# A change to a kernel

A Trainium2 kernel in raw Bass. Each change is traced through the code before it is run; then its result is given, and at the end why.

## The inputs

From the reference program:

~~~python
D_MODEL = 2048
BATCH = 1
SEQ = 512
DEPTH = 1
CTX_LEN = 256
GRID_W = 64
D_MIX = D_MODEL
D_GDN = D_MIX // 2
D_RWKV = D_MIX - D_GDN
GDN_HEAD = 128
GDN_HEADS = D_GDN // GDN_HEAD
RWKV_HEAD = 64
RWKV_HEADS = D_RWKV // RWKV_HEAD
CONV_K = 5
CHUNK = 64
LORA_W = 96
LORA_A = 96
EPS = 1e-6
GN_EPS = 64e-5
GDN_COLS = 4 * D_GDN + 4 * GDN_HEADS
RWKV_SHIFT_COLS = 3 * D_RWKV + 2 * LORA_W + 2 * LORA_A
RWKV_COLS = RWKV_SHIFT_COLS + D_RWKV
IN_COLS = GDN_COLS + RWKV_COLS
_first_inputs = first_inputs
_narrow_inputs = first_inputs
D_MIX_2 = D_MODEL
HEAD_DIM = 64
D_ATTN = D_MIX_2 // 2
D_CONV = D_MIX_2 - D_ATTN
N_Q_HEADS = D_ATTN // HEAD_DIM
N_KV_HEADS = 4
GQA_GROUP = N_Q_HEADS // N_KV_HEADS
D_KV = N_KV_HEADS * HEAD_DIM
WINDOW = 128
BLOCK = 128
CONV_WIDTH = 31
CONV_GROUPS = D_CONV // HEAD_DIM
N_BUCKETS = 32
MAX_DISTANCE = 128
LN_EPS = 1e-5
ALPHA = (2.0 * DEPTH) ** 0.25
BETA = (8.0 * DEPTH) ** -0.25
D_IN = sum(SPLIT_SIZES)
_first_inputs_2 = second_inputs
def setup_inputs(seed=0):
    out = dict(first_inputs(seed))
    for name, value in second_inputs(seed + 1).items():
        if name != "x":
            out[name + "_2"] = value
    return out
def setup_inputs(seed=0):
    import zlib
    import numpy as np
    out = dict(_drawn_inputs(seed))
    spreads = {}
    factors = {'sinks_2': 2.88, 'conv_b_2': 8.0}
    for name, (base, spread) in spreads.items():
        noise = np.random.default_rng([zlib.crc32(name.encode()), seed]).standard_normal(out[name].shape)
        drawn = base * np.exp(spread * noise) if base else spread * noise
        out[name] = jnp.asarray(drawn.astype(out[name].dtype))
    for name, factor in factors.items():
        out[name] = (out[name] * factor).astype(out[name].dtype)
    return out
~~~

## The kernel

This version passes the check below. Parts that the changes do not touch are left out, as marked.

~~~python
import math
from contextlib import ExitStack
import concourse.bass as bass
from concourse import mybir
F32 = mybir.dt.float32
F32R = mybir.dt.float32r
ALU = mybir.AluOpType
ACT = mybir.ActivationFunctionType
AX_X = mybir.AxisListType.X
P = 128
D = 2048
KT = D // P
LAT, CTX = 512, 256
TOK = LAT + CTX
GH = 8
PAIRS = 8
# ... lines 17 to 100 left out
        S = {}
# ... lines 102 to 147 left out
def phase_mod(nc, e):
    io, hT, par, cst, gate, mod2, carve, pr = (e[k] for k in ("io", "hT", "par", "cst", "gate", "mod2", "carve", "pr"))
    S, pj, xu, tp8, ones, ident, rows = (e[k] for k in ("S", "pj", "xu", "tp8", "ones", "ident", "rows"))
# ... lines 151 to 168 left out
    with nc.Block() as block:
# ... lines 170 to 174 left out
        def _(sp):
            sp.dma_start(par[:], io["par"]).then_inc(S["a_par"], 16)
            for s in range(SLOTS):
                sp.dma_start(ada[:, s], io["w_ada"][s // 4, :, (s % 4) * SK:(s % 4 + 1) * SK]).then_inc(S[f"a_w{s}"], 16)
# ... lines 179 to 183 left out
            with sp.Fori(1, GROUPS // 2) as i:
                for s in range(SLOTS):
                    sp.wait_ge(S["a_used"], (i - 1) * SLOTS + s + 1)
                    sp.dma_start(ada[:, s], io["w_ada"][bass.ds(i * 2 + s // 4, 1), :, (s % 4) * SK:(s % 4 + 1) * SK]
# ... lines 188 to 286 left out
    io, hT, carve, S, pj, rows = (e[k] for k in ("io", "hT", "carve", "S", "pj", "rows"))
# ... lines 288 to 425 left out
G_STEPS = {6 + n: range(3 * n, 3 * n + 3) for n in range(5)}
G_TURNED, G_DONE = 6, 10
G_EARLY = 11
def delta_core(nc, e, free):
    io, S, xu, tp, pjl, pjc, ident, ones, lmask, incl, pr = (
        e[k] for k in ("io", "S", "xu", "tp", "pjl", "pjc", "ident", "ones", "lmask", "incl", "pr"))
    gc, gate_rows, ydram, ga_d, gv_d, gs_d = (e[k] for k in ("gc", "gate_rows", "ydram", "ga_d", "gv_d", "gs_d"))
    Z, LBr, LB, ZBr, ZB, tm, bmask = (free[k] for k in ("Z", "LBr", "LB", "ZBr", "ZB", "tm", "bmask"))
# ... lines 434 to 476 left out
    def delta_sync(sp):
# ... lines 478 to 494 left out
        def hops(a):
            sp.wait_ge(S["g_ltc"], 2 * a + 2)
            blocks_out(sp, e, S, "g", a, LT[a % 2], range(8))
            blocks_in(sp, e, S, "g", a, LBr, LB)
            inverse_out(sp, e, S, "g", a, ZBr, ZB)
# ... lines 500 to 512 left out
        for m in range(GH):
            if m + 2 < GH:
                sp.wait_ge(S["g_ltc"], 2 * (m + 2) + 2)
                blocks_out(sp, e, S, "g", m + 2, LT[m % 2], range(8))
                blocks_in(sp, e, S, "g", m + 2, LBr, LB)
# ... lines 518 to 524 left out
            if m + 2 < GH:
                inverse_out(sp, e, S, "g", m + 2, ZBr, ZB)
# ... lines 527 to 531 left out
    def delta_tensor(pe):
        def start(a, n):
# ... lines 534 to 543 left out
            elif n == 2:
# ... lines 545 to 548 left out
        def invert(b, n):
# ... lines 550 to 558 left out
            elif n in G_LEFT:
# ... lines 560 to 565 left out
            elif n in G_RIGHT:
# ... lines 567 to 572 left out
            elif n in (G_VALUES, G_KEYS):
# ... lines 574 to 590 left out
        def scan(m):
# ... lines 592 to 594 left out
            for j in range(UN):
# ... lines 596 to 616 left out
                if j >= 2:
                    if j > 2:
                        pe.wait_ge(S["g_o"], m * 8 + 2 * (j - 2))
                    elif m:
# ... lines 621 to 627 left out
        def rest(heads_out):
            for n in range(18):
# ... lines 630 to 633 left out
                if 1 < n:
                    if n == 2:
                        pe.wait_ge(S["r_lu"], 256)
# ... lines 637 to 643 left out
    def delta_scalar(act):
# ... lines 645 to 659 left out
        def norm(m, n):
# ... lines 661 to 663 left out
            elif n == 2:
# ... lines 665 to 679 left out
                    act.wait_ge(S["g_sa"], m * 12 + 2 * j + d + 1)
                    act.activation(SA[:, d], xu[d][:, P:2 * P], ACT.Copy).then_inc(S["g_sac"], 1)
                fill(m, 3 * j + 1)
                fill(m, 3 * j + 2)
        def rest(heads_out):
            act.wait_ge(S["g_v0"], 1)
            for n in range(18):
                if n in OUT_ACT:
                    heads_out(OUT_ACT.index(n))
                start(1, n)
                invert(0, n)
            act.wait_ge(S["r_st"], 1 + 16 * PAIRS)
            start(2, 0)
            for m in range(GH):
                scan(m)
            for n in range(3):
                norm(GH - 1, n)
        return start, rest
    def delta_vector(dve):
        n_ = [0]
        def link(ins):
            n_[0] += 1
            ins.then_inc(S["g_v"], 1)
            dve.wait_ge(S["g_v"], n_[0])
        def start(a, n):
            if n == 0:
                dve.wait_ge(S["g_lg"], a * 64 + 64)
                if a >= 3:
                    dve.wait_ge(S["g_vkc"], 4 * (a - 2))
                for d in range(2):
                    Gu = G[:, d].rearrange("p (u h t) -> p u h t", h=2, t=64)
                    for hf in range(2):
                        q = d if hf == d else 4 + d
                        dve.tensor_tensor(ET[:, d, :, 64 * hf:64 * hf + 64], Gu[:, :, hf],
                                          gc[:, a, q].unsqueeze(2).to_broadcast([P, UN, 64]), ALU.subtract)
                    end = 0 if d else P - 1
                    last = dve.tensor_tensor(tail[a % 3][:, d], G[:, d, end:TOK:P], gc[:, a, 4 + d], ALU.subtract)
                last.then_inc(S["g_d"], 1)
            elif n == 1:
                dve.wait_ge(S["g_e"], 2 * a + 2)
                for d in range(2):
                    dve.wait_ge(S["g_lt"], 2 * a + d + 1)
                    dve.tensor_tensor(LT[a % 2][:, d], tp[:, d], ET[:, d], ALU.mult).then_inc(S["g_ltc"], 1)
            elif n == 2:
                dve.wait_ge(S["g_ltc"], 2 * a + 2)
                for d in range(2):
                    link(dve.tensor_tensor(ET[:, d, 0:4], ET[:, d, 0:4], incl[d].unsqueeze(1).to_broadcast([P, 4, P]), ALU.mult))
# ... lines 727 to 741 stand in the diff
                for d in range(2):
                    dve.tensor_tensor(TT[b % 2][:, d].rearrange("p u (b j) -> p u b j", j=16), Z[:, d].unsqueeze(2).to_broadcast([P, UN, 8, 16]),
                                      bmask.unsqueeze(1).unsqueeze(3).to_broadcast([P, UN, 8, 16]), ALU.mult).then_inc(S["g_t"], 1)
            elif n in G_LEFT:
                l = G_LEFT.index(n) + 1
                s = size(l)
                for d in range(2):
                    dve.wait_ge(S["g_x"], b * NX + (l - 1) * 2 + d + 1)
                    mk = lmask(l + 3, d).rearrange("p (n b) -> p n b", b=s).unsqueeze(1).to_broadcast([P, UN, 64 // s, s])
                    dve.tensor_tensor(Xs[:, d].rearrange("p u (n b) -> p u n b", b=s), halves(tp[:, d], s, d), mk, ALU.mult).then_inc(S["g_xs"], 1)
            elif n in G_RIGHT:
                l = G_RIGHT.index(n) + 1
                s = size(l)
                for d in range(2):
                    dve.wait_ge(S["g_u"], b * NX + (l - 1) * 2 + d + 1)
                    v = halves(T[:, d], s, d)
                    dve.tensor_tensor(v, v, tp[:, d, :, 0:64].rearrange("p u (n b) -> p u n b", b=s), ALU.add).then_inc(S["g_t"], 1)
            elif n in (G_VALUES, G_KEYS):
                w = n - G_VALUES
                dve.wait_ge(S["g_vk"], 2 * b + w + 1)
                for d in range(2):
                    dst, c = (KL[b % 2][:, d], tail[b % 3][:, d]) if w else (bV[b % 2][:, d], gc[:, b, 2 + d])
                    dve.tensor_tensor(dst, tp[:, w], c.unsqueeze(2).to_broadcast([P, UN, P]), ALU.mult).then_inc(S["g_vkc"], 1)
        def norm(m, n):
            if n == 4:
                dve.wait_ge(S["g_rt"], m + 1)
                link(dve.reciprocal(nr, nr))
            elif n == 5:
                link(dve.tensor_tensor(oT, oT, nr, ALU.mult))
                if m:
                    dve.wait_ge(S["g_st"], 16 * m)
                dve.scalar_tensor_tensor(ybuf, oT, pr("gp", 1, 16 * m + 15), zs[m % 2], ALU.mult, ALU.mult).then_inc(S["g_y"], 1)
        def fill(m, n):
            if m >= 1:
                norm(m - 1, n)
            if m + 1 < GH and n < 3:
                invert(m + 1, n)
            if m + 2 < GH and n:
                start(m + 2, n)
            if m + 3 < GH and n == G_EARLY:
                start(m + 3, 0)
            if m + 1 < GH and n >= 3:
                invert(m + 1, n)
        def scan(m):
            dve.wait_ge(S["g_lc"], m * 16 + 16)
            for j in range(UN):
# ... lines 788 to 826 left out
            start(2, 0)
            dve.wait_ge(S["g_sh"], 1)
            dve.tensor_tensor(gate[:], shares[:, 0:KT], pr("b_ada", 96).rearrange("p (n s) -> p n s", s=2)[:, 32:48, 0], ALU.add)
            dve.tensor_tensor(mod2[:], shares[:, KT:64], pr("b_ada2", 48), ALU.add).then_inc(S["g_md"], 1)
            for m in range(GH):
                scan(m)
            for n in range(4, 6):
                norm(GH - 1, n)
            dve.wait_ge(S["g_md"], 1)
        return start, rest
    return delta_sync, delta_tensor, delta_scalar, delta_vector
def stream(sp, e, src, half, tiles, start=0):
    ring, w_loaded, w_used = e["ring"], e["w_loaded"], e["w_used"]
    with sp.Fori(start, tiles // 2) as i:
        for s in range(RING):
            sp.wait_ge(w_used, half + (i - 1) * RING + s + 1)
            sp.dma_start(ring[:, s], src[bass.ds(i * 2 + s // 2, 1), :, (s % 2) * HK:(s % 2 + 1) * HK]
                         .rearrange("a p k c -> p (a k) c")).then_inc(w_loaded[s], 16)
DONE = 2
def split_weights(pool, e, done, loaded, first, halves_n):
    S, ring, w_loaded, w_used = (e[k] for k in ("S", "ring", "w_loaded", "w_used"))
    hi, lo = e["parts"]
    one = e["ones"][:, 0:1].to_broadcast([P, HK * P])
    with pool.Fori(0, halves_n // RING) as i:
        for s in range(RING):
            h, l = hi[:, s % 2], lo[:, s % 2]
            w = ring[:, s].rearrange("p k c -> p (k c)")
            pool.wait_ge(w_loaded[s], loaded + 16 + i * 16)
            pool.wait_ge(S[done], DONE + first + i * RING + s - 1)
            pool.tensor_tensor(h, w, one, ALU.mult).then_inc(S[done + "h"], 1)
            pool.wait_ge(S[done + "h"], first + i * RING + s + 1)
            pool.tensor_tensor(l, w, h.bitcast(F32), ALU.subtract).then_inc(w_used, 1)
def column_tile(pe, e, done, lat, ready, each=None):
    S, high, low, w_used = (e[k] for k in ("S", "high", "low", "w_used"))
    w_high, w_low = e["parts"]
    for hf in range(2):
        pe.wait_ge(w_used, ready + hf)
        wh, wl = w_high[:, hf], w_low[:, hf]
        for k in range(HK):
            kk = hf * HK + k
            c = slice(k * P, k * P + P)
            if each:
                pe.wait_ge(S[each], kk + 1)
            ah, al = high[:, kk], low[:, kk]
            pe.matmul(lat, wh[:, c], ah, start=kk == 0, stop=False)
            pe.matmul(lat, wh[:, c], al, start=False, stop=False)
            last = pe.matmul(lat, wl[:, c], ah, start=False, stop=kk == KT - 1)
# ... lines 874 to 881 stand in the diff
    ("BT", "turn0", "next", "LC", "left1", "CT", "right1", "MB", "turn1", "left2", "MC", "right2", "turn2"))}
def blocks_out(eng, e, S, q, a, LT, of):
    for g in of:
        s, at = slice(16 * g, 16 * g + 16), 16 * g % LT.shape[3]
        eng.dma_start(e["lb_d"][:, g].rearrange("u (i j) -> i u j", j=16),
                      LT[s].rearrange("p d u t -> p (d u) t")[:, :, at:at + 16]).then_inc(S[q + "_h1"], 16)
def blocks_in(sp, e, S, q, a, LBr, LB):
    sp.wait_ge(S[q + "_h1"], 128 * a + 128)
    for d, dst in enumerate((LBr[0:48], LB[64:112])):
        sp.dma_start(dst, e["lb_d"][6 * d:6 * d + 6].rearrange("u g c -> (u g) c")).then_inc(S[q + "_h2"], 16)
def blocks_turn(dve, S, q, a, LBr, LB):
    dve.wait_ge(S[q + "_h2"], 32 * a + 32)
    dve.tensor_copy(LB[0:48], LBr[0:48, ::-1]).then_inc(S[q + "_fl"], 1)
def inverse_turn(dve, S, q, a, ZBr, ZB):
    dve.wait_ge(S[q + "_z"], (a + 1) * (STEPS + 1))
    dve.tensor_copy(ZBr[0:48], ZB[0:48, ::-1]).then_inc(S[q + "_fb"], 1)
def inverse_out(sp, e, S, q, a, ZBr, ZB):
    sp.wait_ge(S[q + "_fb"], a + 1)
    for d, z in enumerate((ZBr[0:48], ZB[64:112])):
        sp.dma_start(e["zb_d"][6 * d:6 * d + 6].rearrange("u g c -> (u g) c"), z).then_inc(S[q + "_h3"], 16)
def inverse_in(eng, e, S, q, a, Z):
    eng.wait_ge(S[q + "_h3"], 32 * a + 32)
    for k in range(4):
        eng.dma_start(Z[32 * k:32 * k + 32].rearrange("p d u j -> p (d u) j"),
                      e["zb_d"][:, 2 * k:2 * k + 2].rearrange("u g (i j) -> (g i) u j", j=16)).then_inc(S[q + "_h4"], 16)
def begin_blocks(dve, S, q, a, ZB, first):
    if not first:
        dve.wait_ge(S[q + "_h3"], 32 * a)
        dve.wait_ge(S[q + "_z"], (STEPS + 1) * a)
    dve.memset(ZB[0:112], 0.0).then_inc(S[q + "_zm"], 1)
    dve.wait_ge(S[q + "_zm"], a + 1)
    dve.memset(ZB[0:112, 0:256:17], 1.0).then_inc(S[q + "_z"], 1)
def step_blocks(dve, S, q, a, k, LB, ZB, tm):
    if k == 0:
        dve.wait_ge(S[q + "_fl"], a + 1)
    dve.wait_ge(S[q + "_z"], a * (STEPS + 1) + k + 1)
    n, w = STEPS - k, k + 1
    l, z = (v[0:112].rearrange("p (i j) -> p i j", j=16) for v in (LB, ZB))
    t = tm[0:112, 0:n * w].rearrange("p (i j) -> p i j", j=w)
# ... lines 921 to 926 stand in the diff
    s, out = r_slots(d, hh), []
    for n, c in enumerate(s):
        if n and s[n - 1] == c - 1:
            out[-1][1] += 1
        else:
            out.append([c, 1, n])
    return out
def r_lat(hh):
    return 2 if hh == 0 else 6
def half_tile(pe, e, lat, ctxp, s, hf):
    high, low, wh, wl = (e[k] for k in ("high", "low", "wh", "wl"))
    for k in range(HK):
        kk = hf * HK + k
        for n, (w, a) in enumerate(((wh, high), (wh, low), (wl, high))):
            first, final = kk == 0 and n == 0, kk == KT - 1 and n == 2
            last = pe.matmul(lat, w[:, s, k], a[:, kk, 0:LAT], start=first, stop=final)
            if ctxp is not None:
                last = pe.matmul(ctxp, w[:, s, k], a[:, kk, LAT:TOK], start=first, stop=final)
    return last
def split_high(act, e, n):
    S = e["S"]
    act.wait_ge(S[f"p_w{n % 2}"], n // 2 * 16 + 16)
    if n >= RING:
        act.wait_ge(S["p_done"], n - RING + 1)
    act.activation(e["wh"][:, n % RING], e["ring2"][:, n % 2], ACT.Copy).then_inc(S["p_hi"], 1)
def split_low(dve, e, n):
    S = e["S"]
    dve.wait_ge(S["p_hi"], n + 1)
    dve.tensor_tensor(e["wl"][:, n % RING], e["ring2"][:, n % 2], e["wh"][:, n % RING].bitcast(F32), ALU.subtract).then_inc(S["p_split"], 1)
def shifts(j, h):
    c0, c1 = j * 1024 + h * P, j * 1024 + h * P + P - 1
    return [1 + q for q in range(c0 // 864, c1 // 864 + 1)], [5 + q for q in range(c0 // 1728, c1 // 1728 + 1)]
def shift(dve, out, x, c, k, p=slice(0, P)):
    lat_o, lat_x = out[p, 0:LAT], x[p, 0:LAT]
    grid_o, grid_x = (v.rearrange("p (r w) -> p r w", w=64) for v in (lat_o, lat_x))
    if k <= 2:
        o, s = (grid_o[:, :, 1:64], grid_x[:, :, 0:63]) if k == 1 else (grid_o[:, :, 0:63], grid_x[:, :, 1:64])
    elif k <= 4:
        o, s = (lat_o[:, 64:LAT], lat_x[:, 0:LAT - 64]) if k == 3 else (lat_o[:, 0:LAT - 64], lat_x[:, 64:LAT])
    else:
        o, s = (out[p, LAT + 1:TOK], x[p, LAT:TOK - 1]) if k == 5 else (out[p, LAT:TOK - 1], x[p, LAT + 1:TOK])
    return dve.scalar_tensor_tensor(o, s, c[p, k:k + 1], o, ALU.mult, ALU.add)
OUT = [16 * sum(4 * len(r_segs(d, hh)) + 1 for hh in range(2)) for d in range(2)]
def phase_proj(nc, e):
    io, carve, S, pj, xu, tp8, blk, istk, rst, RP, pr = (
        e[k] for k in ("io", "carve", "S", "pj", "xu", "tp8", "blk", "istk", "rst", "RP", "pr"))
    C, cst, unused = (e[k] for k in ("C", "cst", "unused"))
# ... lines 974 to 1019 left out
    with nc.Block() as block:
# ... lines 1021 to 1025 left out
        def _(sp):
# ... lines 1027 to 1104 left out
            def head(h):
                t, more, after = 40 + 4 * h, h < GH - 1, h < GH - 2
# ... lines 1107 to 1110 left out
                if more:
# ... lines 1112 to 1114 left out
                if more:
# ... lines 1116 to 1220 left out
            def weights(n):
                if n < 2 * TILES:
                    split_high(act, e, n)
# ... lines 1224 to 1407 left out
        def _(dve):
# ... lines 1409 to 1413 left out
            def weights(m):
                if m < 2 * TILES:
                    split_low(dve, e, m)
# ... lines 1417 to 1487 left out
            def head(h):
                m = 16 + 8 * (PAIRS + h)
                more = h < GH - 1
                if more:
# ... lines 1492 to 1508 left out
                if more:
# ... lines 1510 to 1587 left out
def phase_rwkv(nc, e):
    io, carve, S, pj, xu, tp8, istk, RP = (
        e[k] for k in ("io", "carve", "S", "pj", "xu", "tp8", "istk", "RP"))
# ... lines 1591 to 1610 left out
    late = carve(LATE, 512)
    e["at"][0] = max(e["at"][0], at_out + 6200)
    at_kept = e["at"][0]
    Z = carve(2, UN, 16)
    LBr, LB, ZBr, ZB, tm = (carve(256) for _ in range(5))
    bmask = carve(12 + 2 * 2 * 64 + 2 * 2 * 32)
    incl64, strict64 = (bmask[:, 12 + q * 128:140 + q * 128].rearrange("p (d t) -> p d t", d=2) for q in range(2))
    rp = carve(R_NPAR)
    mean, rstd = carve(8), carve(8)
    eps = carve(1)
    arena = e["arena"]
    free = dict(Z=Z, LBr=LBr, LB=LB, ZBr=ZBr, ZB=ZB, tm=tm, bmask=bmask[:, 0:8], soon=soon, G=G, LT=delta_LT, ET=ET,
                then=arena[:, at_set:at_out], last=arena[:, at_out:at_kept])
    delta_sync, delta_tensor, delta_scalar, delta_vector = delta_core(nc, e, free)
    csk, acc = e["csk"], e["arena"][:, CORE - 16 * 512:].rearrange("p (g c) -> p g c", c=512)
    assert e["at"][0] <= CORE - 16 * 512, e["at"][0]
    group_banks = tp8[:].rearrange("p a b c -> p (a b c)").rearrange("p (s d x) -> p s d x", s=2, d=2)[:, :, :, 0:UN * 64]
    W_, SA_ = (xu[0][:, q * 128:q * 128 + 128].rearrange("p (d t) -> p d t", d=2) for q in range(2))
    DS_ = xu[1][:, 0:128].rearrange("p (d t) -> p d t", d=2)
    outs = [b[:, 0:LAT].rearrange("p (c t) -> p c t", t=64) for b in (pj[2], pj[0])]
    HEADS = (slice(0, 64), slice(64, 128))
    MERGE = 3
    NT, NX = 2 * MERGE, 2 * MERGE - 2
    SET = 64
    def bank(a, name):
        return group_banks[:, (a + R_ORDER_OF[name]) % 2].rearrange("p d (u t) -> p d u t", t=64)
    def chunk(hh, j, d):
        return R_ORDER[d][6 * hh + j]
    def slot(hh, j, d):
        return r_slots(d, hh).index(chunk(hh, j, d))
    def lmask64(level, d):
        at = 12 + 2 * 2 * 64 + ((level - 4) * 2 + d) * 32
        return bmask[:, at:at + 32]
    def load_set(eng, a, there):
        i, hh = a // 2, a % 2
        eng.dma_start(RX[hh][:].rearrange("p d u t -> p d (u t)"), rx_d[i, hh, :, :, 0:NL[hh]].rearrange("p d u t -> p d (u t)")).then_inc(there, 16)
        eng.dma_start(KX[hh][:].rearrange("p d u t -> p (d u t)"), rk_d[i, hh, 0].rearrange("p d u t -> p (d u t)")).then_inc(there, 16)
        eng.dma_start(V[hh][:].rearrange("p d u t -> p (d u t)"), rv_d[i, hh].rearrange("p d u t -> p (d u t)")).then_inc(there, 16)
        eng.dma_start(eg[hh][:].rearrange("p d u -> p (d u)"), re_d[i, hh].rearrange("p d u -> p (d u)")).then_inc(there, 16)
    def set_there(eng, a):
        if a:
            eng.wait_ge(S["r_lp"], a * SET)
        else:
            eng.wait_ge(S["r_ls"], SET)
    def outs_by(m):
        return m // 2 * 32 + (8 if m % 2 == 0 else 32)
    def states_by(m, j):
        return m // 2 * 13 + m % 2 * 6 + j + 1
    with nc.Block() as block:
        @block.gpsimd
# ... lines 1661 to 1670 stand in the diff
                for q in of:
                    dst = (KA, BX, CX)[q][a % 2]
                    sp.dma_start(dst[:].rearrange("p d u t -> p (d u t)"),
                                 rk_d[a // 2, a % 2, q].rearrange("p d u t -> p (d u t)")).then_inc(S[("r_la", "r_lc")[a % 2]], 16)
            def load_rest(i):
                sp.wait_ge(S["r_y"], 1 + i)
                sp.dma_start(bv[:], rb_d[i]).then_inc(S["r_lb"], 16)
                sp.dma_start(z[:], rz_d[i]).then_inc(S["r_lb"], 16)
            def blocks_there(a):
                sp.wait_ge(S["r_pa"], a * 2 + 2)
                blocks_out(sp, e, S, "r", a, LT[a % 2], range(4))
                blocks_in(sp, e, S, "r", a, LBr, LB)
            def blocks_back(a):
                inverse_out(sp, e, S, "r", a, ZBr, ZB)
                inverse_in(sp, e, S, "r", a, Z)
            load_a(0, (0, 1))
            sp.dma_start(bmask, io["base16"]).then_inc(S["r_b16"], 16)
            load_a(1)
            blocks_there(0)
            blocks_back(0)
            for a in range(1, 2 * PAIRS):
                blocks_there(a)
                if a + 1 < 2 * PAIRS:
                    sp.wait_ge(S["r_q"], a * 6)
                    load_a(a + 1)
                if a % 2 == 0:
                    load_rest(a // 2 - 1)
                blocks_back(a)
            load_rest(PAIRS - 1)
            delta_sync(sp)
        @block.tensor
        def _(pe):
            delta_start, delta_rest = delta_tensor(pe)
            def done(last, sem):
                for ins in last:
                    ins.then_inc(S[sem], 1)
            def products(a):
                o = bank(a - 1, "next")
                if a:
                    pe.wait_ge(S["r_pe"], a * 2 - 1)
                pe.wait_ge(S[("r_la", "r_lc")[a % 2]], a // 2 * 48 + 48)
                for d in range(2):
                    for u in range(UN):
                        last = [pe.matmul(o[hs, d, u], BX[a % 2][hs, d, u], KA[a % 2][hs, d, u], start=True, stop=True) for hs in HEADS]
                    done(last, "r_p")
            def group(a, name):
                hh, o = a % 2, bank(a, name)
# ... lines 1718 to 1720 left out
                elif name == "LC":
                    pe.wait_ge(S["r_tt"], a * NT + 2)
                elif name == "CT":
                    pe.wait_ge(S["r_pd"], a * 3 + 1)
                elif name == "MB":
# ... lines 1726 to 1735 left out
            def turn_back(a, l):
# ... lines 1737 to 1739 left out
                elif l == 0:
                    pe.wait_ge(S["r_pa"], 2)
                elif l == 2:
# ... lines 1743 to 1749 left out
            def left(a, l):
# ... lines 1751 to 1753 left out
                elif a + 1 < 2 * PAIRS:
# ... lines 1755 to 1810 left out
                                pe.matmul(O[hs, c], RX[hh][hs, d, u], St[hs, d], start=begins, stop=False, skip_group_check=True)
                            for hs in HEADS:
                                pe.matmul(O[hs, c], MC[hh][hs, d, u], V[hh][hs, d, u], start=False, stop=False, skip_group_check=True)
                    fill(3 * j)
                    pe.wait_ge(S["r_wc"], m * 6 + j + 1)
                    for d, c, u in at:
                        last = [pe.matmul(SA_[hs, d], TT[hh][hs, d, u], W[hs, d], start=True, stop=True) for hs in HEADS]
                    done(last, "r_sa")
                    fill(3 * j + 1)
                    pe.wait_ge(S["r_sac"], m * 6 + j + 1)
                    for d, c, u in at:
                        last = [pe.matmul(DS_[hs, d], BT[hh][hs, d, u], SA[j % 2][hs, d], start=False, stop=True, skip_group_check=True)
                                for hs in HEADS]
                    done(last, "r_ds")
                    for d, c, u in at:
                        if c < 8:
                            done([pe.matmul(O[hs, c], MB[hh][hs, d, u], SA[j % 2][hs, d], start=False, stop=True, skip_group_check=True)
                                  for hs in HEADS], "r_o")
                    fill(3 * j + 2)
            def heads_out(i):
                pe.wait_ge(S["r_yx"], i + 1)
                for c in range(8):
                    last = [pe.matmul(outs[i % 2][hs, c], Oc[hs, c], istk[hs], start=True, stop=True) for hs in HEADS]
                done(last, "r_yt")
            def pair(i, more, first=False):
                def fill0(n):
                    prepare(i * 2 + 1, n)
                    if n == OUT_AT and not first:
                        heads_out(i - 1)
                def fill1(n):
                    if more:
                        prepare(i * 2 + 2, n)
                    else:
                        delta_start(0, n)
                scan(i, 0, fill0)
                scan(i, 1, fill1)
            products(0)
            for n in range(18):
                prepare(0, n)
            pair(0, True, True)
            for i in range(1, PAIRS - 1):
                pair(i, True)
            pair(PAIRS - 1, False)
            delta_rest(lambda: heads_out(PAIRS - 1))
        @block.scalar
        def _(act):
            delta_start, delta_rest = delta_scalar(act)
# ... lines 1858 to 1863 stand in the diff
                    act.wait_ge(S["r_p"], a * 8 + 2 * d if a else 2 * d + 2)
                    act.activation(LT[a % 2][:, d], o[:, d], ACT.Copy).then_inc(S["r_pa"], 1)
                act.wait_ge(S["r_pa"], a * 2 + 2)
                blocks_out(act, e, S, "r", a, LT[a % 2], range(4, 8))
            def prepare(a, n):
                if n in (R_BT, R_CT):
                    dst, name = (BT, "BT") if n == R_BT else (CT, "CT")
                    act.wait_ge(S["r_p"], a * 8 + (6 if n == R_BT else 12 if a + 1 < 2 * PAIRS else 8))
                    act.activation(dst[a % 2][:], bank(a, name), ACT.Copy).then_inc(S["r_pe"], 1)
                if n in R_TURN:
                    l = R_TURN.index(n)
                    o, b = bank(a, f"turn{l}"), 8 << l
                    for d in range(2):
                        act.wait_ge(S["r_tr"], a * 2 * NT + l * 4 + 2 * d + 2)
                        t, s = (halves(TT[a % 2][:, d], b, 1 - d), halves(o[:, d], b, 1 - d)) if l else (T[:, d], o[:, d])
                        act.activation(t, s, ACT.Copy).then_inc(S["r_tt"], 1)
                if n == R_NEXT and a + 1 < 2 * PAIRS:
                    products(a + 1)
            def scan(i, hh, fill):
                m = i * 2 + hh
                for j in range(UN):
                    act.wait_ge(S["r_w"], m * 12 + 2 * j + 2)
                    if j:
                        act.wait_ge(S["r_sa"], m * 12 + 2 * j)
                    act.activation(W[:], W_, ACT.Copy, scale=-1.0).then_inc(S["r_wc"], 1)
                    if j == 0 and m + 1 < 2 * PAIRS:
# ... lines 1890 to 1895 stand in the diff
                    act.activation(osq[:].rearrange("p c t -> p (c t)"), Oc[:].rearrange("p c t -> p (c t)"), ACT.Square).then_inc(S["r_sq"], 1)
                elif n == 1:
                    act.wait_ge(S["r_vr"], i + 1)
                    act.activation(rstd[:], rstd[:], ACT.Sqrt, bias=eps[:], scale=1.0 / 64).then_inc(S["r_sd"], 1)
                elif n == 2:
                    act.wait_ge(S["r_lb"], i * 32 + 32)
                    act.activation(zs[:], z[:], ACT.Sigmoid).then_inc(S["r_zs"], 1)
                else:
                    act.wait_ge(S["r_y"], 1 + i + 1)
                    act.dma_start(ydram[i + 8], ybuf[:]).then_inc(S["r_st"], 16)
            def pair(i, more, first=False):
                def fill0(n):
                    if n in OUT_ACT and not first:
                        heads_out(i - 1, OUT_ACT.index(n))
                    prepare(i * 2 + 1, n)
                def fill1(n):
                    if more:
                        prepare(i * 2 + 2, n)
                    else:
                        delta_start(0, n)
                scan(i, 0, fill0)
                scan(i, 1, fill1)
            products(0)
            for n in range(18):
                prepare(0, n)
            pair(0, True, True)
            for i in range(1, PAIRS - 1):
                pair(i, True)
            pair(PAIRS - 1, False)
            delta_rest(lambda n: heads_out(PAIRS - 1, n))
        @block.vector
        def _(dve):
            delta_start, delta_rest = delta_vector(dve)
            n_ = [0]
            def link(ins):
                n_[0] += 1
                ins.then_inc(S["r_v"], 1)
                dve.wait_ge(S["r_v"], n_[0])
            dve.memset(eps[:], 64e-5).then_inc(S["r_v0"], 1)
            dve.memset(LB, 0.0).then_inc(S["r_v0"], 1)
            dve.wait_ge(S["r_v0"], 2)
            dve.wait_ge(S["r_b16"], 16)
            def group(a, name, n):
                hh, o = a % 2, bank(a, name)
                dve.wait_ge(S["r_q"], a * 6 + 2 * n + 2)
                dst, mask, nu = {"LC": (LC, strict64, UN), "MB": (MB, incl64, NL[hh]), "MC": (MC, incl64, NL[hh])}[name]
                dve.tensor_tensor(dst[hh][:], o[:, :, 0:nu], mask.unsqueeze(2).to_broadcast([P, 2, nu, 64]), ALU.mult).then_inc(S["r_pd"], 1)
            def spread(a):
                dve.wait_ge(S["r_h4"], 64 * a + 64)
# ... lines 1945 to 1958 stand in the diff
                for q, (at, name) in enumerate(((R_LC, "LC"), (R_MB, "MB"), (R_MC, "MC"))):
                    if n == at:
                        group(a, name, q)
                if n in R_LEFT:
                    l = R_LEFT.index(n) + 1
                    b, o = 8 << l, bank(a, f"left{l}")
                    for d in range(2):
                        dve.wait_ge(S["r_x"], a * 2 * NX + (l - 1) * 4 + 2 * d + 2)
                        mk = lmask64(l + 3, d).rearrange("p (n b) -> p n b", b=b).unsqueeze(1).to_broadcast([P, UN, 32 // b, b])
                        dve.tensor_tensor(Xs[:, d].rearrange("p u (n b) -> p u n b", b=b), halves(o[:, d], b, d), mk, ALU.mult).then_inc(S["r_xs"], 1)
                if n in R_RIGHT:
                    l = R_RIGHT.index(n) + 1
                    b, o = 8 << l, bank(a, f"right{l}")
                    for d in range(2):
                        dve.wait_ge(S["r_u"], a * 2 * NX + (l - 1) * 4 + 2 * d + 2)
                        v = halves(T[:, d], b, d)
                        dve.tensor_tensor(v, v, o[:, d, :, 0:32].rearrange("p u (n b) -> p u n b", b=b), ALU.add).then_inc(S["r_t"], 1)
            def later(m, n):
                which = 0 if m < 4 else 2
                at = sum(LATER.get(q, 0) for q in range(n))
                for k in range(at, at + LATER.get(n, 0)):
                    c, a = csk[:, 3 * k + which:3 * k + which + 1], acc[:, m]
                    dve.wait_ge(S[f"r_lw{k % LATE}"], m * (256 // LATE) + k // LATE * 16 + 16)
                    if k == 0:
                        dve.tensor_scalar(a, late[:, k % LATE], c, None, ALU.mult).then_inc(S["r_lu"], 1)
                    else:
                        dve.wait_ge(S["r_lu"], m * 16 + k)
                        dve.scalar_tensor_tensor(a, late[:, k % LATE], c, a, ALU.mult, ALU.add).then_inc(S["r_lu"], 1)
            def scan(i, hh, fill):
                m = i * 2 + hh
                egs = eg[hh][:].rearrange("p d u -> p (d u)")
                for j in range(UN):
                    u0, u1 = slot(hh, j, 0), UN + slot(hh, j, 1)
                    if j == 0:
                        set_there(dve, m)
                    fill(3 * j)
                    later(m, 3 * j)
                    dve.wait_ge(S["r_sa"], m * 12 + 2 * j + 2)
                    dve.tensor_copy(SA[j % 2][:], SA_).then_inc(S["r_sac"], 1)
                    fill(3 * j + 1)
                    later(m, 3 * j + 1)
                    dve.wait_ge(S["r_ds"], m * 12 + 2 * j + 2)
                    dve.tensor_tensor(St[:], DS_, egs[:, u0:u1 + 1:u1 - u0].unsqueeze(2).to_broadcast([P, 2, 64]), ALU.mult).then_inc(S["r_s"], 1)
                    fill(3 * j + 2)
                    later(m, 3 * j + 2)
            def heads_out(i, n):
                O, yT = outs[i % 2], outs[i % 2].rearrange("p c t -> p (c t)")
                if n == 0:
                    dve.wait_ge(S["r_o"], outs_by(2 * i + 1))
                    link(dve.tensor_copy(rp[:], RP[:, i]))
                    link(dve.tensor_reduce(mean[:], O, AX_X, ALU.add))
                    link(dve.tensor_scalar(mean[:], mean[:], 1.0 / 64, None, ALU.mult))
                    dve.tensor_tensor(Oc[:], O, mean.unsqueeze(2).to_broadcast([P, 8, 64]), ALU.subtract).then_inc(S["r_oc"], 1)
                elif n == 1:
                    dve.wait_ge(S["r_sq"], i + 1)
                    dve.tensor_reduce(rstd[:], osq[:], AX_X, ALU.add).then_inc(S["r_vr"], 1)
                elif n == 2:
                    dve.wait_ge(S["r_sd"], i + 1)
                    link(dve.reciprocal(rstd[:], rstd[:]))
                    dve.tensor_tensor(Oc[:], Oc[:], rstd.unsqueeze(2).to_broadcast([P, 8, 64]), ALU.mult).then_inc(S["r_yx"], 1)
                    dve.wait_ge(S["r_zs"], i + 1)
                    link(dve.tensor_tensor(z[:], z[:], zs[:], ALU.mult))
                else:
                    dve.wait_ge(S["r_yt"], 2 * i + 2)
                    link(dve.scalar_tensor_tensor(bv[:], yT, rp[:, R_GG:R_GG + 1], bv[:], ALU.mult, ALU.add))
                    dve.wait_ge(S["r_st"], 1 + i * 16)
                    dve.scalar_tensor_tensor(ybuf[:], bv[:], rp[:, R_GB:R_GB + 1], z[:], ALU.add, ALU.mult).then_inc(S["r_y"], 1)
            def pair(i, more, first=False):
                def fill0(n):
# ... lines 2028 to 2039 stand in the diff
                    dve.wait_ge(S["r_s"], i * 13)
                dve.memset(St[:], 0.0).then_inc(S["r_s"], 1)
# ... lines 2042 to 2051 stand in the diff
            pair(PAIRS - 1, False)
            delta_rest(lambda n: heads_out(PAIRS - 1, n))
def phase_out(nc, e):
    io, carve, S, pj, gate, mod2, pr, ones = (e[k] for k in ("io", "carve", "S", "pj", "gate", "mod2", "pr", "ones"))
    ydram, w_used, bias_rows, cst, C = e["ydram"], e["w_used"], e["bias_rows"], e["cst"], e["C"]
    xdram, x_saved, unused = e["xdram"], e["x_saved"], e["unused"]
    high, low = e["high"], e["low"]
    X = carve(KT, LAT)
    whole = carve(KT, LAT)
    sq = carve(2, LAT)
    rstd = carve(LAT)
    scl = carve(KT)
    win = carve(768)
    rel = carve(384)
    eps = carve(1)
    half = io["base_o"]
    banks = [pj[0][:, 0:LAT], e["xu"][0][:, 0:LAT]]
    kv_banks = banks + [e["xu"][1][:, 0:LAT], pj[2][:, 0:LAT]]
    ring, w_loaded = e["ring"], e["w_loaded"]
    with nc.Block() as block:
        @block.gpsimd
        def _(pool):
            pool.memset(unused[:, 0:1], 0.0).then_inc(S["o_r"], 2)
            pool.memset(unused[:, 1:2], 0.0).then_inc(S["o_done"], DONE)
            split_weights(pool, e, "o_done", loads(half), 0, 2 * KT + 8)
        @block.sync
        def _(sp):
            def weights(src, at, s):
                sp.wait_ge(w_used, at - RING + s + 1)
                sp.dma_start(ring[:, s], src[s // 2, :, s % 2 * HK:s % 2 * HK + HK]).then_inc(w_loaded[s], 16)
            weights(io["w_out"], half, 0)
            for q in range(8):
                sp.dma_start(whole[:, 2 * q:2 * q + 2], ydram[2 * q:2 * q + 2].rearrange("k p t -> p k t")).then_inc(S[f"o_y{q}"], 16)
                if q == 1:
                    weights(io["w_out"], half, 1)
            weights(io["w_out"], half, 2)
            weights(io["w_out"], half, 3)
            sp.dma_start(X[:, 0:4], io["xT"][:, 0:4]).then_inc(S["o_x"], 16)
            sp.dma_start(X[:, 4:KT], io["xT"][:, 4:KT]).then_inc(S["o_xx"], 16)
            stream(sp, e, io["w_out"], half, KT, 1)
            stream(sp, e, io["w_kv"], half + 2 * KT, 4)
            for s in range(RING):
                weights(io["w_2"], half + 2 * KT + 8, s)
        @block.scalar
        def _(act):
            act.dma_start(win[0:32], io["win"]).then_inc(S["o_w"], 16)
            for k in range(KT):
# ... lines 2099 to 2178 left out
def phase_two(nc, e):
    io, ring, carve, S, pj, xu, tp8, pr, ones, ident, mod2, out = (
        e[k] for k in ("io", "ring", "carve", "S", "pj", "xu", "tp8", "pr", "ones", "ident", "mod2", "out"))
# ... lines 2182 to 2225 left out
    with nc.Block() as block:
# ... lines 2227 to 2520 left out
        def _(dve):
# ... lines 2522 to 2552 left out
            def conv(u, a, b):
                w, x = cw[:, u], ub[u % 2]
                for o in range(a, b):
# ... lines 2556 to 2560 left out
                    elif o < 30:
# ... lines 2562 to 2673 left out
p_bs p_bv p_bz p_cs p_done p_ev p_ex p_hi p_ka p_kr p_lo p_lw p_mix p_mv p_out p_pre p_rk p_rt p_sg p_split p_sq p_ss p_th p_v p_v0 p_vc p_vs p_vt p_vx p_w0 p_w1 p_x p_zs r_b16 r_ds r_la r_lc r_lb r_ls r_lp r_m r_o r_oc r_p r_pa r_pe r_q r_s r_sa r_sac r_sd r_sq r_st r_t r_tr r_tt r_u r_v r_v0 r_vr r_w r_wc r_x r_xs r_y r_yt r_yx r_z r_zero r_zs r_lu r_lw0 r_lw1 r_lw2 r_lw3 r_h1 r_h2 r_h3 r_h4 r_fl r_fb r_zm r_pd
# ... lines 2675 to 2730 left out
def kernel(**inputs):
# ... lines 2732 to 2744 left out
    arr["w_ada"] = np.concatenate([tiles(a["w_ada"], 512), tiles(a["w_ada_2"], 512)])
# ... lines 2746 to 2809 left out
    io = {}
# ... lines 2811 to 2813 left out
        io[name] = nc.dram_tensor(f"in_{name}", v.shape, _mybir.dt.from_np(v.dtype), kind="ExternalInput").ap()
# ... lines 2815 to 2832 left out
~~~

## The check

Each version is built for the chip and then run in the instruction-level simulator with its race detector on. The run must end, and the outputs must be finite and agree with the reference within bounds. A version can fail by a data race, a semaphore race, a deadlock, NaN or inf, wrong values, a read of memory that it has not written, or a refusal by the build. The simulator fills memory that was never written with NaN and refuses most reads of bytes that still belong to an earlier tile.

## Change 1, to the kernel above

~~~diff
--- before.py
+++ after.py
@@ -727,15 +727,6 @@
                 dve.wait_ge(S["g_mt"], a + 1)
                 for d in range(2):
                     dve.tensor_tensor(MT[a % 3][:, d], tp[:, 0, 0:4], ET[:, d, 0:4], ALU.mult).then_inc(S["g_mtc"], 1)
-            elif n == 3:
-                begin_blocks(dve, S, "g", a, ZB, a == 0)
-            elif n in G_STEPS:
-                if n == G_TURNED:
-                    blocks_turn(dve, S, "g", a, LBr, LB)
-                for k in G_STEPS[n]:
-                    step_blocks(dve, S, "g", a, k, LB, ZB, tm)
-                if n == G_DONE:
-                    inverse_turn(dve, S, "g", a, ZBr, ZB)
         def invert(b, n):
             if n == 0:
                 dve.wait_ge(S["g_h4"], 64 * b + 64)
@@ -874,8 +865,7 @@
         last.then_inc(S[done], 1)
 STEPS = 15
 LATE = 4
-LATER = {0: 1, 2: 1, 3: 1, 4: 2, 5: 1, 6: 1, 8: 1, 9: 1, 13: 2, 14: 2, 15: 1, 16: 1, 17: 1}
-R_STEPS = {5: range(0, 2), 6: range(2, 4), 7: range(4, 6), 8: range(6, 8), 9: range(8, 10), 11: range(10, 13), 12: range(13, 15)}
+LATER = {0: 1, 2: 1, 3: 1, 4: 1, 5: 1, 6: 1, 7: 1, 8: 1, 9: 1, 11: 1, 12: 1, 13: 1, 14: 1, 15: 1, 16: 1, 17: 1}
 R_SPREAD, R_BT, R_NEXT, R_LC, R_CT, R_MB, R_MC, R_TURNED, R_DONE = 0, 0, 1, 2, 4, 6, 9, 5, 12
 R_TURN, R_LEFT, R_RIGHT = (1, 7, 11), (3, 8), (5, 10)
 R_ORDER_OF = {name: n for n, name in enumerate(
@@ -921,6 +911,12 @@
     dve.tensor_tensor(t, l[:, k + 1:16, k:k + 1].to_broadcast([112, n, w]), z[:, k:k + 1, 0:w].to_broadcast([112, n, w]), ALU.mult).then_inc(S[q + "_m"], 1)
     dve.wait_ge(S[q + "_m"], a * STEPS + k + 1)
     dve.tensor_tensor(z[:, k + 1:16, 0:w], z[:, k + 1:16, 0:w], t, ALU.subtract).then_inc(S[q + "_z"], 1)
+def inverse_blocks(eng, S, q, a, LBr, LB, ZB, ZBr, tm):
+    begin_blocks(eng, S, q, a, ZB, a == 0)
+    blocks_turn(eng, S, q, a, LBr, LB)
+    for k in range(STEPS):
+        step_blocks(eng, S, q, a, k, LB, ZB, tm)
+    inverse_turn(eng, S, q, a, ZBr, ZB)
 def r_slots(d, hh):
     return sorted(R_ORDER[d][6 * hh:6 * hh + 6])
 def r_segs(d, hh):
@@ -1661,10 +1657,12 @@
         def _(pool):
             for n, name in enumerate(("r_y", "r_st")):
                 pool.memset(unused[:, n:n + 1], 0.0).then_inc(S[name], 1)
-            for x in range(256):
-                if x >= LATE:
-                    pool.wait_ge(S["r_lu"], x - LATE + 1)
-                pool.dma_start(late[:, x % LATE], io["w_ada"][8 + x // 16, :, x % 16]).then_inc(S[f"r_lw{x % LATE}"], 16)
+            for a in range(2 * PAIRS):
+                inverse_blocks(pool, S, "r", a, LBr, LB, ZB, ZBr, tm)
+            pool.wait_ge(S["r_fb"], 2 * PAIRS)
+            pool.wait_ge(S["r_h3"], 2 * PAIRS * 32)
+            for a in range(GH):
+                inverse_blocks(pool, S, "g", a, LBr, LB, ZB, ZBr, tm)
         @block.sync
         def _(sp):
             def load_a(a, of=(0, 1, 2)):
@@ -1858,6 +1856,13 @@
             act.dma_start(CX[0][:].rearrange("p d u t -> p (d u t)"), rk_d[0, 0, 2].rearrange("p d u t -> p (d u t)")).then_inc(S["r_la"], 16)
             load_set(act, 0, S["r_ls"])
             act.wait_ge(S["r_v0"], 2)
+            def weights(x):
+                if x < 256:
+                    if x >= LATE:
+                        act.wait_ge(S["r_lu"], x - LATE + 1)
+                    act.dma_start(late[:, x % LATE], io["w_ada"][8 + x // 16, :, x % 16]).then_inc(S[f"r_lw{x % LATE}"], 16)
+            for x in range(LATE):
+                weights(x)
             def products(a):
                 o = bank(a - 1, "next")
                 for d in range(2):
@@ -1890,6 +1895,8 @@
                         load_set(act, m + 1, S["r_lp"])
                     for n in range(3 * j, 3 * j + 3):
                         fill(n)
+                        if n in LATER:
+                            weights(m * 16 + sum(LATER.get(q, 0) for q in range(n)) + LATE)
             def heads_out(i, n):
                 if n == 0:
                     act.wait_ge(S["r_oc"], i + 1)
@@ -1945,14 +1952,6 @@
                 dve.tensor_tensor(TT[a % 2][:].rearrange("p d u (b j) -> p (d u) b j", j=16),
                                   Z[:].rearrange("p d u j -> p (d u) j").unsqueeze(2).to_broadcast([P, 2 * UN, 4, 16]),
                                   bmask[:, 8:12].unsqueeze(1).unsqueeze(3).to_broadcast([P, 2 * UN, 4, 16]), ALU.mult).then_inc(S["r_t"], 2)
-            def blocks(a, n):
-                if n == R_TURNED:
-                    begin_blocks(dve, S, "r", a, ZB, a == 0)
-                    blocks_turn(dve, S, "r", a, LBr, LB)
-                for k in R_STEPS.get(n, ()):
-                    step_blocks(dve, S, "r", a, k, LB, ZB, tm)
-                if n == R_DONE:
-                    inverse_turn(dve, S, "r", a, ZBr, ZB)
             def prepare(a, n):
                 if n == R_SPREAD:
                     spread(a)
@@ -2028,12 +2027,9 @@
                     if n in OUT_DVE and not first:
                         heads_out(i - 1, OUT_DVE.index(n))
                     prepare(i * 2 + 1, n)
-                    if more:
-                        blocks(i * 2 + 2, n)
                 def fill1(n):
                     if more:
                         prepare(i * 2 + 2, n)
-                        blocks(i * 2 + 3, n)
                     else:
                         delta_start(0, n)
                 if i:
@@ -2042,10 +2038,7 @@
                 scan(i, 0, fill0)
                 scan(i, 1, fill1)
             for n in range(18):
-                blocks(0, n)
-            for n in range(18):
                 prepare(0, n)
-                blocks(1, n)
             pair(0, True, True)
             for i in range(1, PAIRS - 1):
                 pair(i, True)
~~~

### Trace

1. The diff, in order:
   - delta_vector `start` loses n==3 and G_STEPS (g-side ZB, LB, LBr, ZBr, tm; semaphores g_zm, g_z, g_m, g_fl, g_fb).
   - LATER is reshaped and R_STEPS dropped.
   - `inverse_blocks` is added.
   - Pool's `late` loads are replaced by 16 r and 8 g block inversions.
   - act gains `weights(x)`: four calls up front, the rest in `scan`.
   - The vector engine loses `blocks` and all its calls.

2. LATER. The old values sum to 1+1+1+2+1+1+1+1+2+2+1+1+1 = 16. The new dict has keys 0, 2 to 9 and 11 to 17, which is 1+8+7 = 16 keys of value 1. `later` therefore still covers k=0..15 for each m. On act, the index at n is `m*16 + sum(q<n) + 4`. For m=0: n=0 gives 4, n=2 gives 5, n=17 gives 19. m=1, n=0 gives 20. m=7, n=8 (seven earlier keys) gives 112+7+4 = 123. m=15, n=12 (ten earlier keys) gives 254, n=13 gives 255, and n=14 gives 256, which is skipped. With x=0..3 up front, every load is issued exactly once.

3. Slot reuse of `late`. For x=4 act waits `r_lu` >= 1, which is the use of slot 0. For x=255 it waits 252, the use of x=251. The reader waits `m*64 + k//4*16 + 16`: x=20 (m=1, k=4) gives 96, and it is the sixth load of slot 0, so 6*16 = 96. Two loads on one `r_lw` semaphore are never in flight together, because the second waits for a use that itself waited for the first. This meets the warning in the Trainium skill's page "DMA: Bandwidth & Descriptors" about DMAs sharing a semaphore.

4. Can act's new wait deadlock? At scan m, trip j, act has passed r_w and issued r_wc, and runs `fill(n)` before `weights`. At n=3j it waits for `later(m,3j)`, which follows the vector engine's fill(3j) and needs no later act work in the printed waits. At 3j+1 the vector engine first needs r_sa = 12m+2j+2; PE needs r_wc = 6m+j+1, already given. At 3j+2 it needs r_ds, and PE needs r_sac, which the vector engine gave. In reverse, x at scan 1, n=0 (x=16) needs act to have passed scan 0, n=13, where index 16 is issued; that lies behind. OUT_ACT and OUT_DVE are left out, so whether a vector heads_out step needs an act step at a larger n cannot be read.

5. Start of Pool. `begin_blocks(a=0)` memsets ZB with no wait. ZB is a fresh carve used for nothing else in the printed phase. LB is cleared by the vector engine under r_v0. Could `blocks_turn` write LB[0:48] before that? It waits r_h2 >= 32. SP reaches blocks_in only after r_pa >= 2 and r_h1 >= 128, and act gives r_pa only after `act.wait_ge(S["r_v0"], 2)`. The clear precedes the DMA into LB[64:112] and Pool's copy. Rows 48 to 63, read by the steps, hold the zeros.

6. Pool's own chain. Each step waits r_z = 16a+k+1, then r_m = 15a+k+1; the product in tm is consumed before r_z rises again. inverse_turn waits 16(a+1): 16 for a=0, 128 for a=7, 256 for a=15. The Trainium skill's page "GPSIMD Engine Reference" warns that consecutive Pool instructions are no barrier between cores. Each dependent pair here has a completion wait, and partitions do not change between producer and consumer. The second memset waits r_zm.

7. Reuse between inversions. The ZB memset for a+1 must follow inverse_turn(a), which read ZB[0:48]. It waits r_h3 >= 32(a+1), whose DMAs SP issues only after r_fb >= a+1. The same wait frees ZBr. SP refills LBr and LB for a+1 only after inverse_out(a), hence after r_fb and after all steps read LB.

8. The r to g handover. The g call at a=0 has first=True and skips both waits. Pool stands first at r_fb >= 16 and r_h3 >= 512; 16 inversions with two DMAs of 16 give exactly 512. ZB, ZBr and tm are free. SP enters delta_sync after inverse_out(15), so LBr is free too.

9. The waits that went with the removed vector code. Was Z protected by it? Formerly r_fb for a+1 came from the vector engine at n=12, after spread(a) at n=0. Now Pool may run ahead. SP's inverse_in(a+1) still follows `r_pa >= 2(a+1)+2`. Act gives that in products(a+1), at prepare(a,1), after its R_TURN l=0 waits on r_tr for a. PE's transpose consumes TT of a, written by spread(a). PE's r_t wait is in the partly omitted turn_back, a part the diff does not touch. With that data dependency Z was already read, and spread had waited r_h4 = 64a+64, so zb_d was read too. The removal leaves this path.

10. The same question for g. Z of m+1 is read by invert(m+1,0) at n=0, while SP's blocks for m+2 wait g_ltc = 2(m+2)+2, given by start(m+2,1) on the same in-order vector queue at n=1. Z is read before SP can reach the next inverse_in. LT[a%2] is rewritten at start(a,1); for a=2 the vector engine has already passed g_h4 >= 128 in invert(1,0), which implies that block's h1 completed, and block 0's before it. For a=7, invert(6,0) waits g_h4 >= 448. The removed g_h2 wait had no unique role here. At the handover, g_ltc for a=0 comes in scan 15, after spread(15) read Z in scan 14.

11. Operands on Pool: SBUF only, starting at partition 0, widths 48 and 112, fp32 tensor_tensor, tensor_copy and memset. No PSUM address appears in them. The reversed and 17-step patterns are along the free dimension. tm needs at most 8*8 = 64 elements of 256. The act DMAs write SBUF without a cast, so HWDGE suits them.

12. Forecast. The riskiest new access is the DMA into Z for block a+1 against spread(a), now that Pool replaces the vector order; it is closed by SP's r_pa wait through act's r_tr wait. The next is act's r_lu wait against the vector heads_out positions, which are unseen. No fault follows from the printed lines, so the version is expected to pass.

Verdict before the run: it passes the check (chance of passing: 84 in 100).

### Result

The version passed the check. It also gave the right result on a Trainium2 chip.

## Why change 1 passed

A near version failed with a data race:

~~~text
RaceCondition: Single-core race (core 0)
WRITE(arena_r) without proper synchronization with prior op READ(arena_r) which is Pool instruction #558, but this WRITE is only synchronized with Pool instructions through #557.
Prior Instruction I-8754 :  PL TensorCopy wait:S[r_z]>=256 out=[dt.float32@arena_r_set+38224:[[49440, 48], [1, 256]]] in=[dt.float32@arena_r_set+38735:[[49440, 48], [-1, 256]]]  update:S[r_fb]++1
Current Instruction I-8755 :  PL Memset out=[dt.float32@arena_r_set+38480:[[49440, 112], [1, 256]]] mode=Const constant=0  update:S[g_zm]++1
~~~

From that version to this one:

~~~diff
--- before.py
+++ after.py
@@ -1660,4 +1660,6 @@
             for a in range(2 * PAIRS):
                 inverse_blocks(pool, S, "r", a, LBr, LB, ZB, ZBr, tm)
+            pool.wait_ge(S["r_fb"], 2 * PAIRS)
+            pool.wait_ge(S["r_h3"], 2 * PAIRS * 32)
             for a in range(GH):
                 inverse_blocks(pool, S, "g", a, LBr, LB, ZB, ZBr, tm)
~~~

The easiest place to break is the handover on Pool from the last "r" inversion to the first "g" one. `inverse_blocks` calls `begin_blocks(eng, S, q, a, ZB, a == 0)`, so the first "g" call skips both waits under `if not first`, although ZB has just served sixteen "r" inversions.

The near version lacks `pool.wait_ge(S["r_fb"], 2 * PAIRS)` and `pool.wait_ge(S["r_h3"], 2 * PAIRS * 32)`. Its message names the pair: I-8754, the TensorCopy of `inverse_turn` that waits `S[r_z]>=256` and reads ZB, and I-8755, the Memset that updates `g_zm` and overwrites it. The memset was synchronized with Pool only through #557, not #558.

In this version `r_fb` >= 16 needs the completion of that copy. `r_h3` >= 16 * 32 = 512 also needs the two outgoing DMAs of each inversion, which read ZBr[0:48] and ZB[64:112]. Which of the two waits alone would suffice is not run.

Within one family, `begin_blocks` waits `32 * a` on `h3`, and SP starts those DMAs only after `fb`.

The rule comes from the message: queue order on Pool does not count as completion. The Trainium skill's GPSIMD page also says that completion does not hold back the next Pool instruction: a core starts it when its own share is finished. The stale read that the page describes is of partitions that a different core wrote; here both operands start at partition 0, so that case is not this pair, and the message is the evidence.

The trace in hindsight. The forecast was right. Step 8 decided it: it saw that the "g" call at a=0 skips both waits and closed this with `r_fb` >= 16 and `r_h3` >= 512. Step 12 ranked the DMA into Z as riskier, while the near run failed at ZB.

Step 4 is false where it says "x=16" is behind "scan 0, n=13, where index 16 is issued". At n=13 the sum is 11 and the index 15; index 16 comes at n=14, where the sum is 12. It is still in scan 0, so the conclusion stands.

Step 4 left the heads_out positions open; the pass shows no deadlock there. Step 9 leaned on the partly omitted `turn_back`, and step 10 on `delta_sync`, most of which is left out; the pass reports no race on either path.

To carry over. When a chain of scratch-buffer work moves to Pool and serves two families in turn, check what the first call of the second family waits for when its `first` flag skips the reuse waits: both the last Pool read and the last outgoing DMAs must be complete.
